# A change to a kernel

A Trainium2 kernel in Tile for eight cores. Each change is traced through the code before it is run; then its result is given, and at the end why.

## The inputs

From the reference program:

~~~python
D_MODEL = 1024
BATCH = 1
SEQ = 2048
DEPTH = 1
D_MIX = D_MODEL
D_LRU = D_MIX // 2
LRU_HEADS = 8
LRU_HEAD_DIM = D_LRU // LRU_HEADS
CONV_WIDTH = 4
LRU_C = 8.0
D_GLA = D_MIX - D_LRU
GLA_HEADS = 4
GLA_DV = D_GLA // GLA_HEADS
GLA_DK = GLA_DV // 2
GLA_GATE_RANK = 16
GLA_GATE_NORM = 16.0
GLA_CHUNK = 64
N_GROUPS = 4
EXPERTS_PER_GROUP = 8
N_EXPERTS = N_GROUPS * EXPERTS_PER_GROUP
TOP_K = 2
D_EXPERT = D_MODEL // 2
MOE_BLOCK = 256
D_IN_PROJ = 2 * D_LRU + 2 * GLA_HEADS * GLA_DK + 2 * D_GLA + GLA_GATE_RANK
EPS = 1e-6
kernel_name = "hybrid_rglru_gla_hmoe_adaln"
_drawn_inputs = setup_float32
def setup_float32(seed: int = 0) -> dict:
    key = jax.random.key(0)
    ks = jax.random.split(key, 32)
    f32 = jnp.float32
    L = DEPTH
    qk = GLA_HEADS * GLA_DK
    def nrm(k, shape, scale):
        return jax.random.normal(k, shape, f32) * scale
    a_c = jax.random.uniform(ks[14], (L, D_LRU), f32, 0.9, 0.999)
    a_base = a_c ** (1.0 / LRU_C)
    lru_lambda = jnp.log(a_base) - jnp.log1p(-a_base)
    return {
        "x": nrm(ks[0], (BATCH, SEQ, D_MODEL), 1.0),
        "c": nrm(ks[1], (BATCH, D_MODEL), 1.0),
        "w_ada": nrm(ks[2], (L, D_MODEL, 6 * D_MODEL), D_MODEL ** -0.5),
        "b_ada": nrm(ks[3], (L, 6 * D_MODEL), 0.02),
        "g_mix": 1.0 + nrm(ks[4], (L, D_MODEL), 0.1),
        "g_ffn": 1.0 + nrm(ks[5], (L, D_MODEL), 0.1),
        "g_final": 1.0 + nrm(ks[6], (D_MODEL,), 0.1),
        "w_in": nrm(ks[7], (L, D_MODEL, D_IN_PROJ), D_MODEL ** -0.5),
        "conv_w": nrm(ks[8], (L, CONV_WIDTH, D_LRU), CONV_WIDTH ** -0.5),
        "conv_b": nrm(ks[9], (L, D_LRU), 0.02),
        "lru_wr": nrm(ks[10], (L, LRU_HEADS, LRU_HEAD_DIM, LRU_HEAD_DIM), LRU_HEAD_DIM ** -0.5),
        "lru_br": nrm(ks[11], (L, D_LRU), 0.02),
        "lru_wi": nrm(ks[12], (L, LRU_HEADS, LRU_HEAD_DIM, LRU_HEAD_DIM), LRU_HEAD_DIM ** -0.5),
        "lru_bi": nrm(ks[13], (L, D_LRU), 0.02),
        "lru_lambda": lru_lambda,
        "gla_wa2": nrm(ks[15], (L, GLA_GATE_RANK, qk), GLA_GATE_RANK ** -0.5),
        "gla_ba": nrm(ks[16], (L, qk), 0.02),
        "gla_gnorm": 1.0 + nrm(ks[17], (L, GLA_DV), 0.1),
        "w_out": nrm(ks[18], (L, D_MIX, D_MODEL), D_MIX ** -0.5),
        "w_coarse": nrm(ks[19], (L, D_MODEL, N_GROUPS), D_MODEL ** -0.5),
        "b_coarse": nrm(ks[20], (L, N_GROUPS), 0.01),
        "w_fine": nrm(ks[21], (L, D_MODEL, N_EXPERTS), D_MODEL ** -0.5),
        "b_fine": nrm(ks[22], (L, N_EXPERTS), 0.01),
        "w_gate": nrm(ks[23], (L, N_EXPERTS, D_MODEL, D_EXPERT), D_MODEL ** -0.5),
        "w_up": nrm(ks[24], (L, N_EXPERTS, D_MODEL, D_EXPERT), D_MODEL ** -0.5),
        "w_down": nrm(ks[25], (L, N_EXPERTS, D_EXPERT, D_MODEL), D_EXPERT ** -0.5),
    }
def setup_float32(seed=0):
    import zlib
    import numpy as np
    out = dict(_drawn_inputs(seed))
    spreads = {}
    factors = {'lru_br': 7.129, 'lru_bi': 4.157, 'gla_ba': 7.774, 'b_coarse': 24.418, 'b_fine': 18.445}
    for name, (base, spread) in spreads.items():
        noise = np.random.default_rng([zlib.crc32(name.encode()), seed]).standard_normal(out[name].shape)
        drawn = base * np.exp(spread * noise) if base else spread * noise
        out[name] = __import__('jax').numpy.asarray(drawn.astype(out[name].dtype))
    for name, factor in factors.items():
        out[name] = (out[name] * factor).astype(out[name].dtype)
    return out
def setup_inputs():
    return {k: jnp.asarray(v).astype(jnp.bfloat16) for k, v in setup_float32(0).items()}
~~~

## The kernel

This version passes the check below. Parts that the changes do not touch are left out, as marked.

~~~python
import numpy as np
import ml_dtypes
from concourse import mybir
import concourse.bass as bass
import concourse.tile as tile
from concourse.replica_groups import get_cc_xor_peer_info
F32 = mybir.dt.float32
BF = mybir.dt.bfloat16
U32 = mybir.dt.uint32
I32 = mybir.dt.int32
ALL = ("core_a", "core_b", "hbm")
G = [list(range(8))]
OP = mybir.AluOpType
ACT = mybir.ActivationFunctionType
AX = mybir.AxisListType
EPS = 1e-6
# ... lines 17 to 19 left out
LNEXP = "natural_log_exp_and_others"
def input_shard_spec():
    return {"c": (None, ALL), "w_ada": (None, ALL, None)}
def kernel(tc, ins, outs):
    nc = tc.nc
    V, A, T, GP, SP = nc.vector, nc.scalar, nc.tensor, nc.gpsimd, nc.sync
    out = outs[0]
    ins = {k: v[(slice(None),) * len(v.shape)] for k, v in ins.items()}
    x = ins["x"][0]
    w_in = ins["w_in"][0].rearrange("(k p) f -> p k f", p=128)
    pid = nc.partition_id()
# ... lines 31 to 43 left out
    with ExitStack() as es:
        P = es.enter_context(tc.sbuf_pool(name="P", bufs=1))
        D = es.enter_context(tc.tile_pool(name="D", bufs=1, space=bass.MemoryType.DRAM))
        ePA = es.enter_context(ExitStack())
        PA = ePA.enter_context(tc.sbuf_pool(name="PA", bufs=1, side="right"))
        xt = PA.tile([128, 2, 1024], BF, name="xt")
        e1 = ePA.enter_context(ExitStack())
        P1 = e1.enter_context(tc.sbuf_pool(name="P1", bufs=1))
        mixin = PA.tile([128, 8, 256], BF, name="mixin")
        w_out = PA.tile([128, 8, 1024], BF, name="w_out")
# ... lines 54 to 59 stand in the diff
        PW = ewin.enter_context(tc.sbuf_pool(name="PW", bufs=1, side="right"))
        e0 = e1.enter_context(ExitStack())
        hT = P1.tile([128, 8, 260], BF, name="hT")
        win = PW.tile([128, 8, 2576], BF, name="win")
        bdr = P1.tile([128, 4, 128], BF, name="bdr")
        bdi = P1.tile([128, 4, 128], BF, name="bdi")
        wa2 = P1.tile([16, 256], BF, name="wa2")
        vrow = P1.tile([128, 128], BF, name="vrow")
        P0 = e0.enter_context(tc.sbuf_pool(name="P0", bufs=1))
# ... lines 69 to 73 left out
        ident, trib, gmask = cb[:, 0:128], cb[:, 128:256], cb[:, 256:384]
# ... lines 75 to 83 left out
        SP.dma_start(out=ccol[:], in_=ins["c"].flatten().rearrange("(p o) -> p o", o=1))
        A.dma_start(out=cb[:], in_=cst_d[:, :])
        SP.dma_start(out=wada[:, 0:2048], in_=ins["w_ada"][0, :, 0:2048])
        SP.dma_start(out=xt[:, 0], in_=x[bass.ds(pid * 256, 128), :])
        A.dma_start(out=xh[:], in_=x[bass.ds(((pid + 7) % 8) * 256 + 252, 4), :])
        SP.dma_start(out=xt[:, 1], in_=x[bass.ds(pid * 256 + 128, 128), :])
# ... lines 90 to 95 stand in the diff
        ones = P.tile([128, 128], BF, name="ones")
        V.memset(ones[:], 1.0)
        segm = P.tile([128, 256], F32, name="segm")
        V.memset(segm[:], 1.0)
# ... lines 100 to 102 left out
        y_d = D.tile([2176, 1024], BF, name="y_d")
        h_d = D.tile([2048, 1024], BF, name="h_d")
        vec = P.tile([128, nvec], F32, name="vec")
        x1hi = P.tile([128, 2, 1024], BF, name="x1hi")
        x1lo = P.tile([128, 2, 1024], BF, name="x1lo")
        gt2bc = P.tile([128, 1024], F32, name="gt2bc")
        gfin = P.tile([128, 1024], BF, name="gfin")
# ... lines 110 to 117 left out
        def after(later, earlier, why):
            tc.add_manual_dep(later.ins, earlier.ins.name, mybir.DependencyInfo(mybir.DependencyClass.Sync, mybir.DependencyReason.DATA), reason=why)
            return later
        sp_last = []
        def spd(dep=None, **kw):
            d_ = SP.dma_start(**kw)
            if sp_last:
                tc.add_manual_dep(d_.ins, sp_last[-1].ins.name, mybir.DependencyInfo(mybir.DependencyClass.NoSync, mybir.DependencyReason.DATA), reason="order")
            if dep is not None:
                after(d_, dep, "pace")
            sp_last.append(d_)
            return d_
        def nosync(later, earlier):
            tc.add_manual_dep(later.ins, earlier.ins.name, mybir.DependencyInfo(mybir.DependencyClass.NoSync, mybir.DependencyReason.DATA), reason="order")
            return later
        def ln_(out, in_, prev, **kw):
            pre = A.preload_act_table_set(LNEXP)
            if prev is not None:
                nosync(pre, prev)
            return nosync(A.activation(out, in_, ACT.Ln, **kw), pre)
        def col(n, i=0, k=1):
            return vec[:, off[n] + i:off[n] + i + k]
        with ExitStack() as ep:
            ps = ep.enter_context(tc.psum_pool(name="ps1", bufs=1))
# ... lines 142 to 152 left out
            mall2 = P1.tile([128, 8, 32], F32, name="mall2")
            def mod_part(j0, j1, mall, w_, ps, tag):
                n = j1 - j0
                pm = ps.tile([128, n, 2], F32, name="pm", tag=tag)
                for j in range(n):
                    T.matmul(pm[:, j, :], lhsT=w_[:, j * 128:(j + 1) * 128], rhs=cs[:], start=True, stop=True)
                V.tensor_reduce(mpart[:, j0:j1], pm[:], axis=AX.X, op=OP.add)
                with tc.collective(replica_groups=G, shared_outs=[mall[:]], sems=1) as cc:
                    cc.remote_dma_broadcast_einops(mall[:], mpart[:, j0:j1], remote_sem=cc.sems[0], repeat="R p f -> S p R f")
                    cc.wait_inc(cc.sems[0], 16, acquire=[mall[:]])
                    return cc.last_trigger
# ... lines 164 to 166 left out
            ss = P0.tile([128, 3], F32, name="ss")
# ... lines 168 to 174 left out
            rs = P0.tile([128, 3], F32, name="rs")
# ... lines 176 to 207 left out
            hb = P1.tile([128, 8], F32, name="hb")
# ... lines 209 to 214 left out
            V.tensor_scalar(hT[:, :, 0:4], hh[:], tab[:, 8:9], None, op0=OP.mult)
            for k in range(8):
                src = pxs[k // 2][:, k % 2]
                if k % 2 == 0:
                    A.activation(hT[:, k, 4:260], src, ACT.Identity, scale=gsc1[:, k:k + 1], bias=mod[:, k:k + 1])
                else:
                    hlast = V.tensor_scalar(hT[:, k, 4:260], src, gsc1[:, k:k + 1], mod[:, k:k + 1], op0=OP.mult, op1=OP.add)
            nosync(V.tensor_scalar(sp[:], col("lru_lambda", 0, 4), 0.0, -1.0, op0=OP.min, op1=OP.mult), hlast)
            V.tensor_tensor(sp[:], sp[:], spa[:], op=OP.add)
# ... lines 224 to 230 stand in the diff
                    for bd, nm in ((bdr, "lru_wr"), (bdi, "lru_wi")):
# ... lines 232 to 239 stand in the diff
                spd(out=win[:, :, a_:b_], in_=w_in[:, :, a_:b_])
            GP.iota(iota[:], pattern=[[1, 256]], base=0, channel_multiplier=0, allow_small_or_imprecise_dtypes=True)
            GP.iota(iotap[:], pattern=[[0, 1]], base=0, channel_multiplier=1, allow_small_or_imprecise_dtypes=True)
        M = e1.enter_context(tc.sbuf_pool(name="M", bufs=1))
        with ExitStack() as ep:
            ps = ep.enter_context(tc.psum_pool(name="ps2", bufs=6))
            pacc = ep.enter_context(tc.psum_pool(name="pacc", bufs=1))
            def proj(c0, n, h0=4):
                p = ps.tile([128, 260], F32, name="pp", tag="t")
                for k in range(8):
                    T.matmul(p[0:n, 0:260 - h0], lhsT=win[:, k, c0:c0 + n], rhs=hT[:, k, h0:260], start=(k == 0), stop=(k == 7))
                return p
            tsum = M.tile([128, 4], F32, name="tsum")
            lxb = M.tile([128, 4, 260], BF, name="lxb")
            xcb = M.tile([128, 4, 256], BF, name="xcb")
            tr = M.tile([128, 4, 256], F32, name="tr")
            ti = M.tile([128, 4, 256], F32, name="ti")
            u = M.tile([128, 4, 256], F32, name="u")
            def lx_proj(t):
                p = proj(t * 128, 128, 0)
                V.tensor_copy(lxb[:, t], p[:])
            def lx_conv(t):
# ... lines 262 to 321 stand in the diff
            bl = M.tile([128, 2, 4], F32, name="bl")
            bc4 = bcum[:].rearrange("p j (n c) -> p j n c", c=64)
            V.tensor_copy(bl[:], bc4[:, :, :, 63:64].squeeze(3))
            bdif = M.tile([128, 2, 4, 64], F32, name="bdif")
            for j in range(2):
                V.tensor_tensor(bdif[:, j], bl[:, j].unsqueeze(2).to_broadcast([128, 4, 64]), bc4[:, j], op=OP.subtract)
            ekl = M.tile([128, 2, 256], F32, name="ekl")
            A.activation(ekl[:], bdif[:].rearrange("p j n c -> p j (n c)"), ACT.Exp, scale=1.0 / 16)
            dn = M.tile([128, 2, 4], F32, name="dn")
            A.activation(dn[:], bl[:], ACT.Exp, scale=1.0 / 16)
# ... lines 332 to 337 stand in the diff
                V.tensor_tensor(kk_[:, j], p[:, 0:256], ekl[:, j], op=OP.mult)
            kkm = M.tile([128, 2, 4, 128], BF, name="kkm")
            GP.memset(kkm[:], 0.0)
            for a in range(2):
                pk = ps.tile([128, 2, 2, 64], BF, name="pk", tag="t")
                for j in range(2):
# ... lines 344 to 349 stand in the diff
                A.activation(th[:, qq], th[:, qq], ACT.Ln, scale=-1.0, bias=1.0)
                V.tensor_tensor(e2[:, qq], e2[:, qq], th[:, qq], op=OP.subtract)
                A.activation(e2[:, qq], e2[:, qq], ACT.Exp, scale=0.5)
            pay = M.tile([128, 266], F32, name="pay")
            for j, p in enumerate((pk0, pk1)):
# ... lines 355 to 358 left out
            for n in range(4):
                a, hf = n // 2, (n % 2) * 64
# ... lines 361 to 364 left out
            for n in range(4):
                for j in range(2):
                    dst = st[:, n, j] if n < 3 else pay[:, j * 128:(j + 1) * 128]
                    if n == 0:
                        V.tensor_copy(dst, pkv[n % 2][:, (n // 2) * 2 + j])
                    else:
                        V.scalar_tensor_tensor(dst, st[:, n - 1, j], dn[:, j, n:n + 1], pkv[n % 2][:, (n // 2) * 2 + j], op0=OP.mult, op1=OP.add)
            for q in range(2):
                qq = slice(2 * q, 2 * q + 2)
                V.scalar_tensor_tensor(u[:, qq], u[:, qq], 0.5, e2[:, qq], op0=OP.mult, op1=OP.mult)
            hl = M.tile([128, 4, 256], F32, name="hl")
            lsum = M.tile([128, 4], F32, name="lsum")
            for t in range(4):
                V.tensor_tensor_scan(hl[:, t], aa[:, t], u[:, t], 0.0, op0=OP.mult, op1=OP.add)
# ... lines 379 to 391 stand in the diff
                cc.wait_inc(cc.sems[0], 16, acquire=[payall[:]])
                pay_trig = cc.last_trigger
            for i in range(4):
                spd(dep=pay_trig, out=y_d[i * 512:(i + 1) * 512, :].rearrange("(a p) d -> p a d", p=128), in_=zt[:].unsqueeze(1).to_broadcast([128, 4, 1024]))
            spd(out=y_d[2048:2176, :], in_=zt[:])
            spd(out=wr36[:, :, 0:4], in_=ins["w_coarse"][0].rearrange("(k p) f -> p k f", p=128))
            spd(out=wr36[:, :, 4:36], in_=ins["w_fine"][0].rearrange("(k p) f -> p k f", p=128))
            spd(out=b36[:, 0:4], in_=ins["b_coarse"])
            spd(out=b36[:, 4:36], in_=ins["b_fine"])
            spd(out=gfin[:], in_=ins["g_final"].unsqueeze(0).broadcast_to([128, 1024]))
            for n in range(1, 4):
                A.copy(Lb[:, :, n], st[:, n - 1])
# ... lines 404 to 416 left out
            gs = th
            gt_ = M.tile([128, 4, 256], F32, name="gt_")
# ... lines 419 to 428 left out
            for h in range(4):
                p = proj(2048 + h * 128, 128)
                gt_last = A.activation(gt_[:, h], p[:, 0:256], ACT.Tanh, scale=0.5)
                V.scalar_tensor_tensor(gs[:, h], gt_[:, h], 1.0, p[:, 0:256], op0=OP.add, op1=OP.mult)
            ewin.close()
            WT = es.enter_context(tc.sbuf_pool(name="WT", bufs=1, side="right", reuse_waits="tile"))
            def wtiles(pool, i):
                return tuple(pool.tile([128, 8, 512], BF, name=f"sw{m}{i}") for m in "gu") + (pool.tile([128, 4, 1024], BF, name=f"swd{i}"),)
            def load_static(i, which, dep=None):
                for q in which:
                    dst, src = sww[i][q], (wg_all, wu_all, wd_all)[q]
# ... lines 440 to 446 stand in the diff
            V.tensor_copy(mhl[:, 0], mod[:, 16:48])
            V.tensor_tensor(mhl[:, 1], mod[:, 16:48], mhl[:, 0], op=OP.subtract)
            for i, dst in enumerate((gt1bc, sh2bc, g2bc, gt2bc)):
                for hf in range(2):
                    p = ps.tile([128, 4, 128], F32, name="pbc", tag="t")
                    for j in range(4):
                        for q in range(2):
                            T.matmul(p[:, j], lhsT=mhl[:, q, i * 8 + hf * 4 + j:i * 8 + hf * 4 + j + 1].to_broadcast([128, 128]), rhs=ident,
                                     start=(q == 0), stop=(q == 1))
                    A.copy(dst[:, hf * 512:(hf + 1) * 512], p[:].rearrange("p j c -> p (j c)"))
# ... lines 457 to 472 left out
            for j in range(2):
                V.tensor_scalar(sin[:, j], payall[:, 0, j * 128:(j + 1) * 128], wts[:, 0, j:j + 1], None, op0=OP.mult)
                for r in range(1, 7):
                    dst = sin[:, j] if r < 6 else sinb[:, j]
                    V.scalar_tensor_tensor(dst, payall[:, r, j * 128:(j + 1) * 128], wts[:, r, j:j + 1], sin[:, j], op0=OP.mult, op1=OP.add)
            osq = M.tile([128, 4, 256], BF, name="osq")
            dsts = [po[h // 2][:].rearrange("p n c -> p (n c)")[:, (h % 2) * 256:(h % 2) * 256 + 256] for h in range(4)]
            for h in range(4):
                j = h // 2
                dst = dsts[h]
                for a in range(2):
                    T.matmul(dst[:, a * 128:(a + 1) * 128], lhsT=vt[:, a, h * 128:(h + 1) * 128], rhs=scm[:, a, h], start=True, stop=False)
                    for n in (2 * a, 2 * a + 1):
                        if n > 0:
# ... lines 487 to 505 stand in the diff
        rt = PB.tile([128, 2, 4], F32, name="rt")
        rall = PB.tile([128, 8, 8], F32, name="rall")
        sww[1].append(PB.tile([128, 4, 1024], BF, name="swd1"))
        sww += [wtiles(PB, i) for i in range(2, 4)]
        with ExitStack() as e2s:
            pw_ = e2s.enter_context(tc.psum_pool(name="pw", bufs=1))
            ps = e2s.enter_context(tc.psum_pool(name="ps3", bufs=4))
            C = e2s.enter_context(tc.sbuf_pool(name="C", bufs=1, side="right"))
            x1 = C.tile([128, 2, 1024], F32, name="x1")
            h2f = C.tile([128, 2, 1024], F32, name="h2f")
            h2hi = C.tile([128, 2, 1024], BF, name="h2hi")
            h2lo = C.tile([128, 2, 1024], BF, name="h2lo")
# ... lines 518 to 520 left out
            rs2 = C.tile([128, 2], F32, name="rs2")
            lg = C.tile([128, 2, 36], F32, name="lg")
            pw = [[pw_.tile([128, 512], F32, name=f"pw{a}{hf}") for hf in range(2)] for a in range(2)]
            def wout(a, hf, k0, k1):
                for k in range(k0, k1):
                    T.matmul(pw[a][hf][:], lhsT=mixin[:, k, a * 128:(a + 1) * 128], rhs=w_out[:, k, hf * 512:(hf + 1) * 512], start=(k == 0), stop=(k == 7))
            for a in range(2):
                for hf in range(2):
                    wout(a, hf, 0, 4)
            def half(a):
                for hf in range(2):
                    wout(a, hf, 4, 8)
                    sl = slice(hf * 512, (hf + 1) * 512)
                    V.tensor_tensor(x1[:, a, sl], pw[a][hf][:], gt1bc[:, sl], op=OP.mult)
# ... lines 535 to 542 stand in the diff
                    V.scalar_tensor_tensor(h2f[:, a, sl], x1[:, a, sl], rs2[:, a:a + 1], g2bc[:, sl], op0=OP.mult, op1=OP.mult)
                    V.tensor_tensor(h2f[:, a, sl], h2f[:, a, sl], sh2bc[:, sl], op=OP.add)
                    A.copy(h2hi[:, a, sl], h2f[:, a, sl])
            def send(cc, a):
# ... lines 547 to 553 stand in the diff
                        T.transpose(pt[:, k], src[:, a, k * 128:(k + 1) * 128], ident)
                    (V.tensor_copy if q else A.copy)(h2T[q][:], pt[:])
                pl = ps.tile([128, 36], F32, name="pl", tag="t")
                T.matmul(pl[:], lhsT=ones[0:1, :], rhs=b36[:], start=True, stop=False)
                for q in range(2):
                    for k in range(8):
                        T.matmul(pl[:], lhsT=h2T[q][:, k], rhs=wr36[:, k], start=False, stop=(k == 7 and q == 1))
                V.tensor_copy(lg[:, a], pl[:])
            cc = e2s.enter_context(tc.collective(replica_groups=G, shared_outs=[h_d[:], rall[:]], sems=3))
            half(0)
# ... lines 564 to 569 stand in the diff
            V.tensor_reduce(cm[:].squeeze(2), lg[:, :, 0:4], axis=AX.X, op=OP.max)
            ce = C.tile([128, 2, 4], F32, name="ce")
            V.tensor_tensor(ce[:], lg[:, :, 0:4], cm[:].to_broadcast([128, 2, 4]), op=OP.subtract)
# ... lines 573 to 575 left out
            A.activation(ce[:], ce[:], ACT.Exp)
            cs_ = C.tile([128, 2], F32, name="cs_")
            V.tensor_reduce(cs_[:], ce[:], axis=AX.X, op=OP.add)
# ... lines 579 to 588 left out
            V.tensor_tensor(dv[:].unsqueeze(2), mx[:, :, 1:2], mx[:, :, 0:1], op=OP.subtract)
            A.activation(dv[:], dv[:], ACT.Exp)
            den = C.tile([128, 2], F32, name="den")
            V.scalar_tensor_tensor(den[:], dv[:], 1.0, cs_[:], op0=OP.add, op1=OP.mult)
            V.reciprocal(rt[:, :, 2:3].squeeze(2), den[:])
            rt_last = V.tensor_tensor(rt[:, :, 3:4], rt[:, :, 2:3], dv[:].unsqueeze(2), op=OP.mult)
            cc.remote_dma_broadcast_einops(rall[:], rt[:].rearrange("p a f -> p (a f)"), remote_sem=cc.sems[2], repeat="R p f -> S p R f")
            cc.wait_inc(cc.sems[2], 16, acquire=[rall[:]])
            for a in range(2):
# ... lines 598 to 604 stand in the diff
            wk = e3s.enter_context(tc.sbuf_pool(name="wk", bufs=2))
# ... lines 606 to 613 stand in the diff
            thr = Q.tile([128, 8], F32, name="thr")
            vals = Q.tile([128, 2, 16, 4, 5], BF, name="vals")
            V.scalar_tensor_tensor(idv[:, 0], tab[:, 9:10].to_broadcast([128, 4]), 4.0, iota[:, 0:4], op0=OP.mult, op1=OP.add)
# ... lines 617 to 624 left out
            def keys(v, base):
# ... lines 626 to 630 left out
                rks = Q.tile(sh, F32, name=f"rks{v}")
# ... lines 632 to 634 left out
                pr = psm.tile(sh, F32, name="prk", tag="s")
                T.matmul(pr[:], lhsT=trib, rhs=mb[:], start=True, stop=False)
                for t in range(15):
                    T.matmul(pr[:, t + 1:16], lhsT=ones[:], rhs=mb[:, t:t + 1].to_broadcast([128, 15 - t, 4]), start=False, stop=(t == 14))
# ... lines 639 to 642 left out
                V.tensor_tensor(vals[:, v, :, :, 3], m1[:], vals[:, v, :, :, 2], op=OP.subtract)
                V.scalar_tensor_tensor(rks[:], pr[:], 1.0, mb[:], op0=OP.add, op1=OP.mult)
                if base is None:
                    V.tensor_scalar(rks[:], rks[:], -1.0, None, op0=OP.add)
# ... lines 647 to 653 stand in the diff
                for t in range(16):
                    V.tensor_scalar(eqs[:, t], iota[:, s * 128:(s + 1) * 128], rks[:, t, i:i + 1], None, op0=OP.is_equal)
                for t in range(16):
                    T.matmul(p[:, 0:5], lhsT=eqs[:, t], rhs=vals[:, v, t, i, :], start=(t == 0), stop=(t == 15))
                l = Q.tile([128, 8], F32, name=f"lst{v}{i}{s}")
                gi = Q.tile([128, 1], U32, name=f"gi{v}{i}{s}")
                si = Q.tile([128, 1], U32, name=f"si{v}{i}{s}")
                V.tensor_copy(l[:, 0:5], p[:, 0:5])
                V.scalar_tensor_tensor(gi[:], l[:, 1:2], 128.0, l[:, 0:1], op0=OP.mult, op1=OP.add)
                V.scalar_tensor_tensor(l[:, 5:6], l[:, 4:5], -1.0, dummy[:], op0=OP.add, op1=OP.mult)
# ... lines 664 to 671 stand in the diff
                for k in range(8):
                    T.transpose(pt[:, k], lst[2][:, k * 128:(k + 1) * 128], ident)
                V.tensor_copy(xgT[:, :, s * 128:(s + 1) * 128], pt[:])
            silu_last = [None]
            def gate_up(xgT, n, wg, wu):
                nn = n * 128
                hid = wk.tile([128, 4, S2], BF, name="hid")
                fpb = 512 // nn
                for f0 in range(0, 4, fpb):
                    pg = pgu.tile([128, fpb, nn], F32, name="pg_", tag="pg")
# ... lines 682 to 707 left out
            def plan():
# ... lines 709 to 729 left out
                V.tensor_reduce(idv[:, 1], le[:], axis=AX.X, op=OP.add)
# ... lines 731 to 733 left out
                V.tensor_reduce(pe[:], le[:], axis=AX.X, op=OP.add)
                V.tensor_tensor(base[:], sid[:], pe[:], op=OP.subtract)
                V.tensor_scalar(base[:], base[:], float(S2), float(S1), op0=OP.mult, op1=OP.add)
            def pair(r, rko):
                xgT = wk.tile([128, 8, S2], BF, name="xgT")
# ... lines 739 to 746 stand in the diff
            rko = None
            rnd = {}
            for i in range(4):
                if i == 0:
# ... lines 751 to 758 stand in the diff
                    rnd[0] = pair(0, rko)
                if i + 1 < 4:
                    xts[i + 1] = wk.tile([128, 8, S2], BF, name="xgT")
                    trans(ls[i + 1], xts[i + 1], 0)
# ... lines 763 to 765 left out
                down(ls[i], 0, hid, sww[i][2])
# ... lines 767 to 771 left out
                trans(rnd[1][1][s], rnd[1][0], s)
            for s in range(2):
                down(rnd[0][1][s], s, hid, sww[0][2])
# ... lines 775 to 782 stand in the diff
                    load_dyn(r)
                    xgT, lst = pair(r, rko)
                    for s in range(2):
                        trans(lst[s], xgT, s)
                    hid = gate_up(xgT, 2, sww[r][0], sww[r][1])
                    for s in range(2):
                        down(lst[s], s, hid, sww[r][2])
        ePB.close()
# ... lines 791 to 824 stand in the diff
                        n = 0
                        if a == 0:
# ... lines 827 to 836 stand in the diff
~~~

## The check

Each version is built for the chip and then run in the instruction-level simulator with its race detector on. The run must end, and the outputs must be finite and agree with the reference within bounds. A version can fail by a data race, a semaphore race, a deadlock, NaN or inf, wrong values, a read of memory that it has not written, or a refusal by the build. The simulator fills memory that was never written with NaN and refuses most reads of bytes that still belong to an earlier tile. Tile gives a tile its slot at its first write; tiles of one tag take their slots in the order in which the code first writes them, while other ready work may be reordered; a deadlock over slots is found when the kernel is built.

## Change 1, to the kernel above

~~~diff
--- before.py
+++ after.py
@@ -54,6 +54,7 @@
         wr36 = PA.tile([128, 8, 36], BF, name="wr36")
         b36 = PA.tile([1, 36], BF, name="b36")
         bcall = PA.tile([128, 8, 1024], BF, name="bcall")
+        GP.memset(bcall[:, 6:8], 0.0)
         bcs3 = [bcall[:, 2 * i:2 * i + 2].rearrange("p a b -> p (a b)").bitcast(F32) for i in range(3)]
         gt1bc, sh2bc, g2bc = bcs3
         ewin = ePA.enter_context(ExitStack())
@@ -90,6 +91,8 @@
         for n, k in names[:8]:
             GP.dma_start(out=vrow[off[n]:off[n] + k, :], in_=ins[n].flatten().rearrange("(a p) -> a p", p=128))
         A.dma_start(out=tab[:], in_=table_d[bass.ds(pid, 1), :].broadcast_to([128, 16]))
+        SP.dma_start(out=win[:, :, 2560:2576], in_=w_in[:, :, 2560:2576])
+        SP.dma_start(out=wa2[:], in_=ins["gla_wa2"][0])
         SP.dma_start(out=win[:, :, 0:256], in_=w_in[:, :, 0:256])
         for n, k in names[8:]:
             GP.dma_start(out=vrow[off[n]:off[n] + k, :], in_=ins[n].flatten().rearrange("(a p) -> a p", p=128))
@@ -224,7 +227,7 @@
             V.tensor_scalar(s4[:], sp[:], -4.0, None, op0=OP.mult)
             nosync(V.tensor_scalar(hb[:], col("lru_br", 0, 8), 0.5, None, op0=OP.mult), hlast)
             first = True
-            for a_, b_ in [(256, 512), (2560, 2576), (1280, 1536), (1536, 2048)]:
+            for a_, b_ in [(256, 512), (1280, 1536), (1536, 2048)]:
                 spd(dep=trig1 if first else None, out=win[:, :, a_:b_], in_=w_in[:, :, a_:b_])
                 first = False
                 if a_ == 256:
@@ -232,8 +235,6 @@
                         src = ins[nm][0].rearrange("(t h) i j -> h i t j", h=2)
                         spd(out=bd[0:64, :, 0:64], in_=src[0])
                         spd(out=bd[64:128, :, 64:128], in_=src[1])
-                if a_ == 2560:
-                    spd(out=wa2[:], in_=ins["gla_wa2"][0])
             wada2 = w_out[:, 0:4].rearrange("p k f -> p (k f)")
             spd(out=wada2, in_=ins["w_ada"][0, :, 2048:6144])
             for a_, b_ in [(1024, 1280), (512, 1024), (2048, 2560)]:
@@ -262,60 +263,35 @@
                 p = ps.tile([128, 256], F32, name="pcv", tag="t")
                 for kk in range(4):
                     T.matmul(p[:], lhsT=cdg[:, t, kk], rhs=lxb[:, t, 1 + kk:257 + kk], start=(kk == 0), stop=(kk == 3))
-                A.activation(xcb[:, t], p[:], ACT.Identity, bias=col("conv_b", t))
+                V.tensor_scalar(xcb[:, t], p[:], col("conv_b", t), None, op0=OP.add)
             def lx_gate(t):
                 pr = ps.tile([128, 2, 256], F32, name="pr", tag="t")
                 T.matmul(pr[:, 0], lhsT=bdr[:, t], rhs=xcb[:, t], start=True, stop=True)
                 T.matmul(pr[:, 1], lhsT=bdi[:, t], rhs=xcb[:, t], start=True, stop=True)
-                A.activation(tr[:, t], pr[:, 0], ACT.Tanh, scale=0.5, bias=hb[:, t:t + 1], accum_out=tsum[:, t:t + 1])
+                t_ = A.activation(tr[:, t], pr[:, 0], ACT.Tanh, scale=0.5, bias=hb[:, t:t + 1], accum_out=tsum[:, t:t + 1])
+                if t == 0:
+                    nosync(t_, ab_last)
                 A.activation(ti[:, t], pr[:, 1], ACT.Tanh, scale=0.5, bias=hb[:, 4 + t:5 + t])
                 V.tensor_scalar(tr[:, t], tr[:, t], 1.0, s4[:, t:t + 1], op0=OP.add, op1=OP.mult)
                 GP.tensor_scalar(ti[:, t], ti[:, t], 1.0, None, op0=OP.add)
                 GP.tensor_tensor(u[:, t], ti[:, t], xcb[:, t], op=OP.mult)
-            lx_proj(0)
-            lx_proj(1)
-            lx_conv(0)
-            lx_proj(2)
-            lx_conv(1)
-            lx_gate(0)
-            lx_proj(3)
-            lx_conv(2)
-            lx_gate(1)
             p = proj(2560, 16)
             glr = M.tile([16, 256], BF, name="glr")
             V.tensor_copy(glr[:], p[0:16, 0:256])
-            lx_conv(3)
-            lx_gate(2)
-            pk0 = proj(1280, 128)
-            lx_gate(3)
-            aa = M.tile([128, 4, 256], F32, name="aa")
-            th = M.tile([128, 4, 256], F32, name="th")
-            e2 = M.tile([128, 4, 256], F32, name="e2")
-            for q in range(2):
-                qq = slice(2 * q, 2 * q + 2)
-                A.activation(aa[:, qq], tr[:, qq], ACT.Exp)
-                th_last = A.activation(th[:, qq], tr[:, qq], ACT.Tanh)
             ab = M.tile([128, 2, 256], F32, name="ab")
             mn = M.tile([128, 2, 256], F32, name="mn")
             bcum = M.tile([128, 2, 256], F32, name="bcum")
+            nba = M.tile([128, 2], F32, name="nba")
+            V.tensor_scalar(nba[:], col("gla_ba", 0, 2), -1.0, None, op0=OP.mult)
             for j in range(2):
                 pg = ps.tile([128, 256], F32, name="pg", tag="t")
                 T.matmul(pg[:], lhsT=wa2[:, j * 128:(j + 1) * 128], rhs=glr[:], start=True, stop=True)
-                A.activation(ab[:, j], pg[:], ACT.Abs, bias=col("gla_ba", j))
                 V.tensor_scalar(mn[:, j], pg[:], col("gla_ba", j), 0.0, op0=OP.add, op1=OP.min)
-            pre = nosync(A.preload_act_table_set(LNEXP), th_last)
-            nosync(A.activation(ab[:], ab[:], ACT.Exp, scale=-1.0), pre)
-            A.activation(ab[:], ab[:], ACT.Ln, bias=1.0)
-            pk1 = proj(1408, 128)
-            vt = M.tile([128, 2, 512], BF, name="vt")
-            for a in range(2):
-                pv = ps.tile([128, 512], F32, name="pv", tag="t")
-                for k in range(8):
-                    T.matmul(pv[:], lhsT=hT[:, k, 4 + a * 128:132 + a * 128], rhs=win[:, k, 1536:2048], start=(k == 0), stop=(k == 7))
-                A.copy(vt[:, a], pv[:])
-            mod_part(16, 48, mall2, wada2, ps, "t")
-            for q in range(2):
-                spd(out=w_out[:, 4 * q:4 * q + 4], in_=ins["w_out"][0].rearrange("(k p) f -> p k f", p=128)[:, 4 * q:4 * q + 4])
+                V.scalar_tensor_tensor(ab[:, j], mn[:, j], 2.0, pg[:], op0=OP.mult, op1=OP.subtract)
+                A.activation(ab[:, j], ab[:, j], ACT.Exp, bias=nba[:, j:j + 1])
+            ab_last = A.activation(ab[:], ab[:], ACT.Ln, bias=1.0)
+            lx_proj(0)
+            lx_proj(1)
             V.tensor_tensor(mn[:], mn[:], ab[:], op=OP.subtract)
             for j in range(2):
                 V.tensor_tensor_scan(bcum[:, j], segm[:], mn[:, j], 0.0, op0=OP.mult, op1=OP.add)
@@ -332,6 +308,38 @@
             eb = M.tile([128, 2, 256], F32, name="eb")
             enb = M.tile([128, 2, 256], F32, name="enb")
             A.activation(enb[:], bcum[:], ACT.Exp, scale=-1.0 / 16)
+            bcs = M.tile([128, 2, 5], F32, name="bcs")
+            V.memset(bcs[:], 0.0)
+            for j in range(2):
+                V.tensor_tensor_scan(bcs[:, j, 1:5], ones[:, 0:4], bl[:, j], 0.0, op0=OP.mult, op1=OP.add)
+            dd = M.tile([128, 2, 5], F32, name="dd")
+            A.activation(dd[:], bcs[:], ACT.Exp, scale=1.0 / 16)
+            lx_conv(0)
+            lx_proj(2)
+            lx_conv(1)
+            lx_gate(0)
+            lx_proj(3)
+            lx_conv(2)
+            lx_gate(1)
+            lx_conv(3)
+            lx_gate(2)
+            pk0 = proj(1280, 128)
+            lx_gate(3)
+            aa = M.tile([128, 4, 256], F32, name="aa")
+            th = M.tile([128, 4, 256], F32, name="th")
+            e2 = M.tile([128, 4, 256], F32, name="e2")
+            for q in range(2):
+                qq = slice(2 * q, 2 * q + 2)
+                A.activation(aa[:, qq], tr[:, qq], ACT.Exp)
+                th_last = A.activation(th[:, qq], tr[:, qq], ACT.Tanh)
+            nosync(A.preload_act_table_set(LNEXP), th_last)
+            pk1 = proj(1408, 128)
+            vt = M.tile([128, 2, 512], BF, name="vt")
+            for a in range(2):
+                pv = ps.tile([128, 512], F32, name="pv", tag="t")
+                for k in range(8):
+                    T.matmul(pv[:], lhsT=hT[:, k, 4 + a * 128:132 + a * 128], rhs=win[:, k, 1536:2048], start=(k == 0), stop=(k == 7))
+                V.tensor_copy(vt[:, a], pv[:])
             kd = M.tile([128, 2, 256], BF, name="kd")
             kk_ = M.tile([128, 2, 256], BF, name="kk_")
             for j, p in enumerate((pk0, pk1)):
@@ -344,6 +352,9 @@
                     T.transpose(pk[:, j].rearrange("p q c -> p (q c)"), kk_[:, j, a * 128:(a + 1) * 128], ident)
                 dst = kkm[:, a].rearrange("p (j q) (b c) -> p j (q b) c", q=2, c=64)[:, :, 0:4:3, :]
                 V.tensor_copy(dst, pk[:])
+            mod_part(16, 48, mall2, wada2, ps, "t")
+            for q in range(2):
+                spd(out=w_out[:, 4 * q:4 * q + 4], in_=ins["w_out"][0].rearrange("(k p) f -> p k f", p=128)[:, 4 * q:4 * q + 4])
             for q in range(2):
                 qq = slice(2 * q, 2 * q + 2)
                 A.activation(e2[:, qq], th[:, qq], ACT.Ln, scale=-2.0, bias=1e-35)
@@ -379,13 +390,7 @@
             V.tensor_copy(pay[:, 262:266], hl[:, :, 255:256].squeeze(2))
             V.scalar_tensor_tensor(lsum[:], tsum[:], 256.0, s4[:], op0=OP.add, op1=OP.mult)
             A.activation(pay[:, 258:262], lsum[:], ACT.Exp)
-            bcs = M.tile([128, 2, 5], F32, name="bcs")
-            V.memset(bcs[:], 0.0)
-            for j in range(2):
-                V.tensor_tensor_scan(bcs[:, j, 1:5], ones[:, 0:4], bl[:, j], 0.0, op0=OP.mult, op1=OP.add)
-            dd = M.tile([128, 2, 5], F32, name="dd")
-            A.activation(dd[:], bcs[:], ACT.Exp, scale=1.0 / 16)
-            pay_last = V.tensor_copy(pay[:, 256:258], dd[:, :, 4:5].squeeze(2))
+            V.tensor_copy(pay[:, 256:258], dd[:, :, 4:5].squeeze(2))
             payall = M.tile([128, 8, 266], F32, name="payall")
             with tc.collective(replica_groups=G, shared_outs=[payall[:]], sems=1) as cc:
                 cc.remote_dma_broadcast_einops(payall[:], pay[:], remote_sem=cc.sems[0], repeat="R p f -> S p R f")
@@ -440,7 +445,7 @@
                     spd(dep=dep, out=dst[:], in_=src[:, bass.ds(pid * 4 + i, 1)].squeeze(1))
             sww = [wtiles(WT, 0), [WT.tile([128, 8, 512], BF, name=f"sw{m}1") for m in "gu"]]
             load_static(0, (0, 1, 2))
-            load_static(1, (0, 1))
+            GP.tensor_scalar(gs[:], gs[:], col("gla_gnorm"), 0.5, op0=OP.mult, op1=OP.mult)
             mod_sum(16, 48, mall2)
             V.scalar_tensor_tensor(mod[:, 32:40], mod[:, 32:40], 1.0, col("g_ffn", 0, 8), op0=OP.add, op1=OP.mult)
             mhl = M.tile([128, 2, 32], BF, name="mhl")
@@ -487,19 +492,20 @@
                             T.matmul(dst[:, n * 64:(n + 1) * 64], lhsT=Lb[:, j, n], rhs=qd[:, h, n * 64:(n + 1) * 64], start=False, stop=False)
                     T.matmul(dst[:, a * 128:(a + 1) * 128], lhsT=sinb[:, j], rhs=qdd[:, h, a * 128:(a + 1) * 128], start=False, stop=True)
                 A.activation(osq[:, h], dst, ACT.Square)
-            ro = gt_
+                V.tensor_tensor(gs[:, h], gs[:, h], dst, op=OP.mult)
             for t in range(4):
                 V.tensor_tensor_scan(hl[:, t], aa[:, t], u[:, t], hin[:, t:t + 1], op0=OP.mult, op1=OP.add)
                 V.tensor_tensor(mixin[:, t], hl[:, t], gy[:, t], op=OP.mult)
+            ro = gt_
             for h in range(4):
                 pq = ps.tile([128, 256], F32, name="pq", tag="t")
                 T.matmul(pq[:], lhsT=ones[:], rhs=osq[:, h], start=True, stop=True)
-                V.tensor_scalar(ro[:, h], pq[:], 1.0 / 128, EPS, op0=OP.mult, op1=OP.add)
-            ln_(ro[:], ro[:], gt_last)
-            A.activation(ro[:], ro[:], ACT.Exp, scale=-0.5)
-            V.scalar_tensor_tensor(gs[:], gs[:], 0.5, ro[:], op0=OP.mult, op1=OP.mult)
-            for h in range(4):
-                V.scalar_tensor_tensor(mixin[:, 4 + h], dsts[h], col("gla_gnorm"), gs[:, h], op0=OP.mult, op1=OP.mult)
+                if h == 0:
+                    ln_(ro[:, h], pq[:], gt_last, scale=1.0 / 128, bias=EPS)
+                else:
+                    A.activation(ro[:, h], pq[:], ACT.Ln, scale=1.0 / 128, bias=EPS)
+                A.activation(ro[:, h], ro[:, h], ACT.Exp, scale=-0.5)
+                V.tensor_tensor(mixin[:, 4 + h], gs[:, h], ro[:, h], op=OP.mult)
         e1.close()
         ePB = es.enter_context(ExitStack())
         PB = ePB.enter_context(tc.sbuf_pool(name="PB", bufs=1, reuse_waits="tile"))
@@ -535,8 +541,7 @@
                     V.tensor_tensor(x1[:, a, sl], x1[:, a, sl], xt[:, a, sl], op=OP.add)
                     A.activation(jk[:, sl], x1[:, a, sl], ACT.Square, accum_out=ss2[:, a, hf:hf + 1])
                 V.tensor_tensor(rs2[:, a:a + 1], ss2[:, a, 0:1], ss2[:, a, 1:2], op=OP.add)
-                V.tensor_scalar(rs2[:, a:a + 1], rs2[:, a:a + 1], 1.0 / 1024, EPS, op0=OP.mult, op1=OP.add)
-                A.activation(rs2[:, a:a + 1], rs2[:, a:a + 1], ACT.Ln)
+                A.activation(rs2[:, a:a + 1], rs2[:, a:a + 1], ACT.Ln, scale=1.0 / 1024, bias=EPS)
                 A.activation(rs2[:, a:a + 1], rs2[:, a:a + 1], ACT.Exp, scale=-0.5)
                 for hf in range(2):
                     sl = slice(hf * 512, (hf + 1) * 512)
@@ -547,7 +552,7 @@
                 cc.remote_dma_broadcast_einops(h_d[:].rearrange("(r a p) d -> a p r d", r=8, a=2)[a], h2hi[:, a],
                                                remote_sem=cc.sems[a], repeat="R p d -> S p R d")
             def route(a):
-                (GP if a == 0 else V).tensor_tensor(h2lo[:, a], h2f[:, a], h2hi[:, a], op=OP.subtract)
+                V.tensor_tensor(h2lo[:, a], h2f[:, a], h2hi[:, a], op=OP.subtract)
                 for q, src in enumerate((h2hi, h2lo)):
                     pt = ps.tile([128, 8, 128], BF, name="pt2", tag="t")
                     for k in range(8):
@@ -564,6 +569,7 @@
             send(cc, 0)
             half(1)
             send(cc, 1)
+            trig_h1 = cc.last_trigger
             route(0)
             route(1)
             cm = C.tile([128, 2, 1], F32, name="cm")
@@ -598,7 +604,7 @@
                 cc.wait_inc(cc.sems[a], 16, acquire=[h_d[:]])
             for a in range(2):
                 A.copy(x1hi[:, a], x1[:, a])
-                GP.tensor_tensor(x1lo[:, a], x1[:, a], x1hi[:, a], op=OP.subtract)
+                V.tensor_tensor(x1lo[:, a], x1[:, a], x1hi[:, a], op=OP.subtract)
         evs = [w_out, bcall]
         with ExitStack() as e3s:
             Q = e3s.enter_context(tc.sbuf_pool(name="Q", bufs=1))
@@ -606,8 +612,8 @@
             psm = e3s.enter_context(tc.psum_pool(name="psm", bufs=1))
             pgu = e3s.enter_context(tc.psum_pool(name="pgu", bufs=2))
             pd = e3s.enter_context(tc.psum_pool(name="pd", bufs=2))
-            load_static(1, (2,), rt_last)
-            load_static(2, (0, 1), rt_last)
+            load_static(1, (0, 1, 2), trig_h1)
+            load_static(2, (0,), trig_h1)
             idv = Q.tile([128, 2, 4], F32, name="idv")
             sid = Q.tile([128, 4], F32, name="sid")
             dummy = Q.tile([128, 1], F32, name="dummy")
@@ -647,7 +653,7 @@
                 else:
                     V.scalar_tensor_tensor(rks[:], rks[:], -1.0, base[:].unsqueeze(1).to_broadcast(sh), op0=OP.add, op1=OP.subtract)
                 return rks
-            gat = [None]
+            gat = [None, 0]
             def make_list(rks, v, i, s):
                 p = psm.tile([128, 8], F32, name="plist", tag="s")
                 eqs = wk.tile([128, 16, 128], BF, name="eqs")
@@ -664,8 +670,9 @@
                 V.tensor_tensor(l[:, 5:6], l[:, 5:6], l[:, 0:1], op=OP.add)
                 V.scalar_tensor_tensor(si[:], l[:, 1:2], 128.0, l[:, 5:6], op0=OP.mult, op1=OP.add)
                 V.tensor_tensor(l[:, 6:7], l[:, 2:3], l[:, 3:4], op=OP.add)
-                xg = wk.tile([128, 1024], BF, name="xg")
-                gat[0] = GP.indirect_dma_start(out=xg[:], out_offset=None, in_=h_d[:], in_offset=bass.IndirectOffsetOnAxis(ap=gi[:], axis=0))
+                xg = w_out[:, gat[1] % 8]
+                gat[1] += 1
+                gat[0] = GP.indirect_dma_start(out=xg, out_offset=None, in_=h_d[:], in_offset=bass.IndirectOffsetOnAxis(ap=gi[:], axis=0))
                 return l, si, xg
             def trans(lst, xgT, s):
                 pt = psm.tile([128, 8, 128], BF, name="pxg")
@@ -739,8 +746,8 @@
                 lst = [make_list(rko, 1, r, s) for s in range(2)]
                 return xgT, lst
             rks = keys(0, None)
-            ls = {0: make_list(rks, 0, 0, 0), 1: make_list(rks, 0, 1, 0)}
-            load_static(2, (2,), gat[0])
+            ls = {i: make_list(rks, 0, i, 0) for i in range(4)}
+            load_static(2, (1, 2), gat[0])
             load_static(3, (0, 1, 2), gat[0])
             plan()
             xts = {}
@@ -751,8 +758,6 @@
                     xts[0] = wk.tile([128, 8, S2], BF, name="xgT")
                     trans(ls[0], xts[0], 0)
                 hid = gate_up(xts[i], 1, sww[i][0], sww[i][1])
-                if i + 2 < 4:
-                    ls[i + 2] = make_list(rks, 0, i + 2, 0)
                 if i == 1:
                     rko = keys(1, base)
                 if i == 2:
@@ -775,8 +780,6 @@
             hid = gate_up(rnd[1][0], 2, sww[1][0], sww[1][1])
             for s in range(2):
                 down(rnd[1][1][s], s, hid, sww[1][2])
-            for a in range(2):
-                GP.memset(evs[a][:], 0.0)
             tv = nc.values_load(tot[0:1, 0:1], min_val=0, max_val=48)
             with tc.If(tv > 16):
                 for r in range(2, ROUNDS):
@@ -791,34 +794,38 @@
         with ExitStack() as e4s:
             Z = e4s.enter_context(tc.sbuf_pool(name="Z", bufs=1))
             ps = e4s.enter_context(tc.psum_pool(name="ps5", bufs=1))
-            rec = [Z.tile([128, 8, 1024], BF, name=f"rec{a}") for a in range(2)]
-            with tc.collective(replica_groups=G, shared_outs=[rec[0][:], rec[1][:]], sems=2) as cc:
-                for a in range(2):
-                    cc.remote_dma_broadcast_einops(rec[a][:], y_d[0:2048, :].rearrange("(s a p) d -> a s p d", s=8, a=2)[a],
+            rec = [Z.tile([64, 8, 1024], BF, name=f"rec{a}") for a in range(4)]
+            with tc.collective(replica_groups=G, shared_outs=[r_[:] for r_ in rec], sems=4) as cc:
+                for a in range(4):
+                    cc.remote_dma_broadcast_einops(rec[a][:], y_d[0:2048, :].rearrange("(s a p) d -> a s p d", s=8, a=4)[a],
                                                    remote_sem=cc.sems[a], rearrange="R S p d -> S p R d")
-                for a in range(2):
+                for a in range(4):
                     cc.wait_inc(cc.sems[a], 16, acquire=[rec[a][:]])
-            cg = e4s.enter_context(tc.collective(replica_groups=G, shared_outs=[evs[0][:], evs[1][:]], sems=2, stream="gather"))
-            outv = out[0].rearrange("(r a p) d -> a p r d", r=8, a=2)
-            for a in range(2):
-                ss = Z.tile([128, 2], F32, name=f"ss{a}")
-                pf = [ps.tile([128, 512], F32, name=f"pf{a}{h}") for h in range(2)]
-                junk = Z.tile([128, 512], F32, name=f"junk{a}")
+            cg = e4s.enter_context(tc.collective(replica_groups=G, shared_outs=[evs[0][:], evs[1][:]], sems=4, stream="gather"))
+            outv = out[0].rearrange("(r a p) d -> a p r d", r=8, a=4)
+            for a in range(4):
+                o_ = (a % 2) * 64
+                ss = Z.tile([64, 2], F32, name=f"ss{a}")
+                pf = [ps.tile([64, 512], F32, name=f"pf{a}{h}") for h in range(2)]
+                junk = Z.tile([64, 512], F32, name=f"junk{a}")
                 for hf in range(2):
                     p = pf[hf]
                     for src in (x1hi, x1lo):
-                        T.matmul(p[:], lhsT=ident, rhs=src[:, a, hf * 512:(hf + 1) * 512], start=(src is x1hi), stop=False)
+                        T.matmul(p[:], lhsT=ident[:, o_:o_ + 64], rhs=src[:, a // 2, hf * 512:(hf + 1) * 512], start=(src is x1hi), stop=False)
                     for r in range(8):
-                        T.matmul(p[:], lhsT=ident, rhs=rec[a][:, r, hf * 512:(hf + 1) * 512], start=False, stop=(r == 7))
-                    A.activation(junk[:], p[:], ACT.Square, accum_out=ss[:, hf:hf + 1])
-                rs = Z.tile([128, 1], F32, name=f"rs{a}")
+                        T.matmul(p[:], lhsT=ident[0:64, 0:64], rhs=rec[a][:, r, hf * 512:(hf + 1) * 512], start=False, stop=(r == 7))
+                    sq_ = A.activation(junk[:], p[:], ACT.Square, accum_out=ss[:, hf:hf + 1])
+                rs = Z.tile([64, 1], F32, name=f"rs{a}")
                 V.tensor_tensor(rs[:], ss[:, 0:1], ss[:, 1:2], op=OP.add)
-                V.tensor_scalar(rs[:], rs[:], 1.0 / 1024, EPS, op0=OP.mult, op1=OP.add)
-                ln_(rs[:], rs[:], silu_last[0] if a == 0 else None)
+                if a == 0:
+                    ln_(rs[:], rs[:], silu_last[0], scale=1.0 / 1024, bias=EPS)
+                else:
+                    A.activation(rs[:], rs[:], ACT.Ln, scale=1.0 / 1024, bias=EPS)
                 A.activation(rs[:], rs[:], ACT.Exp, scale=-0.5)
-                fin = Z.tile([128, 1024], BF, name=f"fin{a}")
+                fin = Z.tile([64, 1024], BF, name=f"fin{a}")
                 for hf in range(2):
-                    V.scalar_tensor_tensor(fin[:, hf * 512:(hf + 1) * 512], pf[hf][:], rs[:], gfin[:, hf * 512:(hf + 1) * 512], op0=OP.mult, op1=OP.mult)
+                    V.scalar_tensor_tensor(fin[:, hf * 512:(hf + 1) * 512], pf[hf][:], rs[:], gfin[0:64, hf * 512:(hf + 1) * 512], op0=OP.mult, op1=OP.mult)
+                dst = evs[a // 2][o_:o_ + 64]
                 for arm in tc.SwitchCoreId([mybir.EngineType.Pool]):
                     r = arm.logical % 8
                     if r == 0:
@@ -827,10 +834,10 @@
                             cg.wait_entry_barrier(synchronizes=[evs[0][:], evs[1][:]])
                         for q in range(1, 8):
                             n += bin(get_cc_xor_peer_info(arm.logical + q, q, node_id_4=arm.node_id_4).peer_dma_mask).count("1")
-                        cg.wait_inc(cg.sems[a], n, acquire=[evs[a][:]])
+                        cg.wait_inc(cg.sems[a], n, acquire=[dst])
                     else:
                         peer = get_cc_xor_peer_info(arm.logical, r, node_id_4=arm.node_id_4)
-                        cg.remote_dma(evs[a][:, r], fin[:], remote_sem=cg.sems[a], pid=peer.peer_pid, routing_id=peer.peer_routing_id,
+                        cg.remote_dma(dst[:, r], fin[:], remote_sem=cg.sems[a], pid=peer.peer_pid, routing_id=peer.peer_routing_id,
                                       dma_engine_mask=peer.peer_dma_mask)
                 SP.dma_start(out=outv[a][:, 0], in_=fin[:])
-                SP.dma_start(out=outv[a][:, 1:8], in_=evs[a][:, 1:8])
+                SP.dma_start(out=outv[a][:, 1:8], in_=dst[:, 1:8])
~~~

### Trace

1. Hunks in order.
- `GP.memset(bcall[:, 6:8], 0.0)` is added.
- Early SP loads of `win` columns 2560:2576 and of `wa2` replace their later `spd` loads.
- `lx_conv` bias moves from ScalarE to VectorE. The forget-gate chain moves ahead of the LRU chain without Abs; `nba` is new, tag "t" order changes, `bcs`/`dd` move up, `vt` copies go to VectorE.
- `mod_part(16, 48, ...)` and the `w_out` loads move down.
- `pay_last` disappears. `load_static(1, (0, 1))` moves to the expert phase.
- GLA norm is refactored: `gs` is multiplied by gnorm and 0.5 on GpSimd, then by `dst`; Ln takes PSUM with scale and bias.
- `rs2` uses Ln scale/bias; `h2lo` and `x1lo` go to VectorE; `trig_h1` paces loads.
- `xg` becomes a slice of `w_out`; four lists are built first.
- The `evs` memsets vanish. The tail goes from 2x128 to 4x64 rows, with 4 semaphores per collective and 8 PSUM tiles.

2. Early loads. `proj(2560, 16)` reads `win[:, k, 2560:2576]`; the new `SP.dma_start(out=win[:, :, 2560:2576], ...)` writes exactly those 16 columns, for all 8 k. `wa2` is [16, 256] and so is `gla_wa2[0]`. Together with 0:256, 256:512, 1280:1536, 1536:2048, 1024:1280, 512:1024 and 2048:2560, all of 0:2576 is covered once. Both writers precede their readers in the code, and Tile places the waits.

3. Is the gate still a log-sigmoid? With z = pg + ba, `mn` = min(z, 0). Then `ab` = 2mn - pg, and the Exp bias `nba` = -ba makes the argument 2·min(z,0) - z = -|z|: for z = 3, 0 - 3; for z = -3, -6 + 3. Ln with bias 1.0 gives ln(1+e^-|z|), and `mn - ab` follows. The Trainium skill allows a VectorE instruction one tensor input from PSUM; the new `scalar_tensor_tensor` has `mn` in SBUF and `pg` in PSUM, so it is legal. `nba` is written before the Exp reads it.

4. Can `nosync(t_, ab_last)` close a cycle? `ab_last` is bound before the first `lx_gate(0)` call and depends on `glr`, `wa2`, `pg`, `mn` and `nba`, none of which needs `tr`. No cycle.

5. Slots of tag "t", 6 bufs. Order: glr p, pg0, pg1, lx0, lx1, cv0, then lx2, cv1, gate0, lx3, cv2, gate1, cv3, gate2, pk0, gate3, pk1, pv0, pv1, the two `pk` transposes, pm. The long holders are pk0 and pk1, freed by `kd`/`kk_`, which read `enb` and `ekl`; those come from `bcum`, whose PSUM sources pg0 and pg1 are far earlier. lx2 needs the slot of glr p, freed by its copy. No holder waits on a later tile. Each tile is at most 2 KiB: `pr` is 2·256·4 = 2048 bytes.

6. `bcs` and `dd` read `bl`, `ones`, both written above. `pay[:, 256:258]` still takes `dd[:, :, 4:5]`. No printed line reads `pay_last`; lines 404 to 416 are left out.

7. `mod_part(16, 48)` moves below `kkm`. Its matmuls read `wada2`, which is `w_out[:, 0:4]`, and the `w_out` loads still come after it in code, so the overwrite waits for those reads. `mall2` is consumed later by `mod_sum(16, 48, mall2)`. Every core runs the same order, so the collectives match.

8. GLA output. Old: dst·gnorm·(gs·0.5·ro). New: (gs·gnorm·0.5)·dst·ro. Equal. `GP.tensor_scalar(gs...)` touches `th` in SBUF with a [128,1] scalar, no PSUM. `V.tensor_tensor(gs[:, h], gs[:, h], dst)` has one PSUM input. ScalarE's Square and this read share a bank; Tile serialises same-bank pairs of different engines. `ro` overwrites `gt_`, whose last reader was the `gs` multiply. Ln with scale 1/128 and bias EPS equals the old mean plus EPS. Is a float bias 1e-6 accepted? The passing Ln takes `bias=1e-35`, and the Trainium skill says bias may be an immediate.

9. Loads. `sww[1]` gets its third member at `sww[1].append(PB.tile(...))` before `load_static(1, (0, 1, 2), trig_h1)`. For i = 2, q = 0 goes there and 1, 2 after `gat[0]`; each weight is loaded once and before `gate_up`. `trig_h1` is read after `send(cc, 1)`, which sets it; the SP loads that `h2hi` needs are queued before the loads paced by it.

10. `xg = w_out[:, gat[1] % 8]`. First four lists take 0 to 3, round 0 takes 4 and 5, round 1 takes 6 and 7; a third round wraps to 0, whose transpose in `trans(ls[0], ...)` is earlier in code. Each slice is [128, 1024] BF, the shape of the old tile. The last `wout` matmul reads `w_out` before the first gather, a tracked WAR. `eqs` cycles over 2 bufs and is freed by the matmuls; `l`, `gi`, `si` have distinct names.

11. Removed `evs` memsets. Cores other than rank 0 still run `SP.dma_start(out=outv[a][:, 1:8], in_=dst[:, 1:8])` with no data received. Is each byte written? `w_out` is fully loaded. `bcall[:, 0:6]` is filled by `gt1bc`, `sh2bc`, `g2bc`, three times 4 KiB, and `bcall[:, 6:8]` by the new memset. So nothing unwritten is read. Could float32 low halves look like bf16 NaN? Yes, in some elements, on ranks 1 to 7 only. In the passing code those ranks stored zeros there, and their own `fin` into rank 0's rows, so their outputs cannot have been compared. On rank 0, `cg.wait_inc(cg.sems[a], n, acquire=[dst])` precedes the store and slots 1 to 7 all arrive.

12. May a peer write rank 0's `evs` while `w_out` is still transposed there? `cg` is opened with both buffers in `shared_outs`, so earlier accesses belong to what is synchronised.

13. Tail shapes. Rows of a rank: a·64 + p for a = 0..3. For a = 0, `ident[:, 0:64]` picks rows 0..63 of `x1hi[:, 0]`; a = 1 picks 64..127; a = 3 picks 64..127 of half 1. `rec[a]` uses `ident[0:64, 0:64]`, K = 64, from partition 0, so all operands start at partition 0. The K = 128 and K = 64 matmuls share row group 0, not disjoint row tiles. `pf` makes 8 tiles of 2 KiB, exactly 8 banks, with the e3s pools closed. Reads of `gfin[0:64]` are legal. `dst` for odd a sits at partition 64, reached only by DMA. Each a has its own semaphore, so n restarts: `n = 0` stands inside the arm for each a.

14. Space. Z is 4·16 + 4·2 + 4·2 = 80 KiB plus bytes, up from 40. WT holds 40 KiB, PA about 41, the named P tiles under 25; PB, Q, wk are closed. The sum is well below 208 KiB.

15. Weighing: no fault was met. The riskiest new access is the remote write into `evs` while `w_out` serves as gather buffer, closed by the opening of `cg` with both buffers in `shared_outs`; second is the unzeroed read of `bcall`, closed by the memset of 6:8. A pass is expected, with residual doubt over unseen uses of `pay_last` and NaN patterns on idle ranks.

Verdict before the run: it passes the check (chance of passing: 77 in 100).

### Result

The version produced NaN or inf.

~~~text
concourse.bass_interp.WorkerFailure: Worker process crashed during simulation: 2 (exit code 1), 3 (exit code 1), 4 (exit code 1), 5 (exit code 1), 6 (exit code 1), 8 (exit code 1)
Worker 2 raised bass_rust.NonfiniteError: bcall_119 has 192 nan elements, 0.04185267857142857%
(The other workers' errors are in this exception's `raised`, and on stderr.)
~~~

## Trying a fix

Step 11 found these NaNs but judged only outputs. 192/0.0418526785714% is 458752 = 64·7·1024: one `dst[:, 1:8]` read of `bcall`, at a = 2 or 3. Worker 2 reads float32 low halves as BF. Only 6:8 is zeroed; 0:6 needs zeros after `half(1)`. `w_out` holds genuine BF.

~~~diff
--- before.py
+++ after.py
@@ -607,4 +607,5 @@
                 V.tensor_tensor(x1lo[:, a], x1[:, a], x1hi[:, a], op=OP.subtract)
         evs = [w_out, bcall]
+        GP.memset(bcall[:, 0:6], 0.0)
         with ExitStack() as e3s:
             Q = e3s.enter_context(tc.sbuf_pool(name="Q", bufs=1))
~~~

With 0:6 zeroed after the float32 vectors' last printed use, and 6:8 already zero, idle ranks store finite values from `bcall`. No space is added; Tile orders the memset after the reads and before the entry barrier's use of `evs`. A left-out later reader of those vectors is unlikely. A race in the four-part tail, hidden by the early stop, is the main remaining doubt. Chance of passing: 85 in 100.

The patched version passed the check.

The pass confirms that the leftover float32 words in `bcall` stopped the run; the patched version was not run on a chip. The memset quiets the check: ranks 1 to 7 still store filler into `out`, now zeros from `bcall`. It takes back part of the removed clearing and adds Pool work before the gathers. Confining the store from `dst[:, 1:8]` to rank 0 would be the other place to mend.

## Why change 1 failed

The rule is that a non-finite element among those that a store reads, in the dtype of that read, ends the run, whether or not the row carries a result; it comes from the message. The other ranks send their `fin` to rank 0, which alone announces arrivals, so on the others nothing replaces the leftovers before the store. Before the change, `GP.memset(evs[a][:], 0.0)` protected these lines. On a chip the DMA would copy these bits into rows that are filler anyway, so only the checker objects.

The trace in hindsight. Step 11 reached the place and let it go, because those ranks' outputs "cannot have been compared". That answers only the question of wrong values. The printed check also requires finite outputs, with no exemption for a rank, and the same step had already found that every rank runs the store from `dst[:, 1:8]` into `out`.

A count would have settled the weight of the suspicion. For `bcall`, slots 1 to 5 give 5 · 512 = 2560 lower halves per partition, and about one random 16-bit pattern in 256 has an all-ones exponent field. The matmuls sum the two bf16 parts held in `mhl`, so the bits are not fully random and the count is only a rough guide, but it was enough to expect some NaN. The message fits: 192 is 3 for each of 64 partitions, and every partition holds the same broadcast values.

Step 15 then kept "NaN patterns on idle ranks" as residual doubt and called the `bcall` read "closed by the memset of 6:8", though that memset leaves the float32 slots untouched. The patched version clears exactly those slots.

To carry over. When a change removes the clearing of a reused buffer, check what dtype last wrote each part and whether any core still reads it as another dtype: float32 words read as bf16 can be NaN, and this check stops on them even in rows that carry no result.
